# A change to a kernel

A Trainium2 kernel in Tile for eight cores. Each change is traced through the code before it is run; then its result is given, and at the end why.

## The inputs

From the reference program:

~~~python
D_MODEL = 1024
BATCH = 1
SEQ = 512
DEPTH = 2
POOL_WIDTH = D_MODEL // 4
FOURIER_WIDTH = D_MODEL // 4
ATTN_WIDTH = D_MODEL // 2
POOL_WINDOWS = (2, 4, 8, 16)
N_POOL_GROUPS = len(POOL_WINDOWS)
POOL_GROUP_DIM = POOL_WIDTH // N_POOL_GROUPS
N_FOURIER_GROUPS = 4
FOURIER_GROUP_DIM = FOURIER_WIDTH // N_FOURIER_GROUPS
ATTN_HEADS = 4
ATTN_HEAD_DIM = ATTN_WIDTH // (2 * ATTN_HEADS)
ATTN_V_DIM = 2 * ATTN_HEAD_DIM
Q_BLOCK = 128
D_FF = 2816
IN_COLS = POOL_WIDTH + FOURIER_WIDTH + 3 * ATTN_WIDTH
NORM_EPS = 1e-6
kernel_name = "hybrid_pool_fourier_diffattn_macaron_encoder"
_drawn_inputs = setup_float32
def setup_float32(seed: int = 0) -> dict:
    key = jax.random.key(0)
    ks = jax.random.split(key, 24)
    f32 = jnp.float32
    def nrm(k, shape, fan_in):
        return jax.random.normal(k, shape, f32) * (fan_in ** -0.5)
    def gain(k, shape):
        return 1.0 + 0.05 * jax.random.normal(k, shape, f32)
    return {
        "x": jax.random.normal(ks[0], (BATCH, SEQ, D_MODEL), f32),
        "ffn1_norm": gain(ks[1], (DEPTH, D_MODEL)),
        "ffn1_w_gate": nrm(ks[2], (DEPTH, D_MODEL, D_FF), D_MODEL),
        "ffn1_w_up": nrm(ks[3], (DEPTH, D_MODEL, D_FF), D_MODEL),
        "ffn1_w_down": nrm(ks[4], (DEPTH, D_FF, D_MODEL), D_FF),
        "mix_norm": gain(ks[5], (DEPTH, D_MODEL)),
        "w_in": nrm(ks[6], (DEPTH, D_MODEL, IN_COLS), D_MODEL),
        "pool_w": nrm(ks[7], (DEPTH, N_POOL_GROUPS, POOL_GROUP_DIM, POOL_GROUP_DIM), POOL_GROUP_DIM),
        "pool_scale": gain(ks[8], (DEPTH, POOL_WIDTH)),
        "fourier_w": nrm(ks[9], (DEPTH, FOURIER_WIDTH, FOURIER_WIDTH), FOURIER_WIDTH),
        "lam_q1": 0.1 * jax.random.normal(ks[10], (DEPTH, ATTN_HEAD_DIM), f32),
        "lam_k1": 0.1 * jax.random.normal(ks[11], (DEPTH, ATTN_HEAD_DIM), f32),
        "lam_q2": 0.1 * jax.random.normal(ks[12], (DEPTH, ATTN_HEAD_DIM), f32),
        "lam_k2": 0.1 * jax.random.normal(ks[13], (DEPTH, ATTN_HEAD_DIM), f32),
        "attn_head_norm": gain(ks[14], (DEPTH, ATTN_WIDTH)),
        "w_out": nrm(ks[15], (DEPTH, D_MODEL, D_MODEL), D_MODEL),
        "ffn2_norm": gain(ks[16], (DEPTH, D_MODEL)),
        "ffn2_w_gate": nrm(ks[17], (DEPTH, D_MODEL, D_FF), D_MODEL),
        "ffn2_w_up": nrm(ks[18], (DEPTH, D_MODEL, D_FF), D_MODEL),
        "ffn2_w_down": nrm(ks[19], (DEPTH, D_FF, D_MODEL), D_FF),
        "final_norm": gain(ks[20], (D_MODEL,)),
    }
def setup_float32(seed=0):
    import zlib
    import numpy as np
    out = dict(_drawn_inputs(seed))
    spreads = {}
    factors = {'lam_k1': 2.683}
    for name, (base, spread) in spreads.items():
        noise = np.random.default_rng([zlib.crc32(name.encode()), seed]).standard_normal(out[name].shape)
        drawn = base * np.exp(spread * noise) if base else spread * noise
        out[name] = __import__('jax').numpy.asarray(drawn.astype(out[name].dtype))
    for name, factor in factors.items():
        out[name] = (out[name] * factor).astype(out[name].dtype)
    return out
def setup_inputs():
    return {k: jnp.asarray(v).astype(jnp.bfloat16) for k, v in setup_float32(0).items()}
~~~

## The kernel

This version passes the check below.

~~~python
import math
import ml_dtypes
import numpy as np
import concourse.bass as bass
from concourse import mybir
F32 = mybir.dt.float32
BF = mybir.dt.bfloat16
I32 = mybir.dt.int32
AF = mybir.ActivationFunctionType
OP = mybir.AluOpType
ET = mybir.EngineType
GROUPS = [list(range(8))]
EPS = 1e-6
WINDOWS = (2, 4, 8, 16)
SLOPES = [2.0 ** (-8.0 * (i + 1) / 4) for i in range(4)]
def input_shard_spec():
    s = ("core_a", "core_b", "hbm")
    return {
        "ffn1_w_gate": (None, None, s),
        "ffn1_w_up": (None, None, s),
        "ffn1_w_down": (None, s, None),
        "ffn2_w_gate": (None, None, s),
        "ffn2_w_up": (None, None, s),
        "ffn2_w_down": (None, s, None),
    }
def _bf(a):
    return np.ascontiguousarray(a).astype(ml_dtypes.bfloat16)
def _tables():
    p = np.arange(128)
    eye = np.eye(128)
    ident = _bf(np.concatenate([eye, 0.5 * eye, np.ones((128, 128))], axis=1))
    s = np.arange(512)
    ang = 2 * np.pi * ((s[:, None] * s[None, :]) % 512) / 512
    cs = np.stack([np.cos(ang), -np.sin(ang)], 0) / math.sqrt(512)
    dft = _bf(cs.reshape(2, 4, 128, 512).transpose(2, 0, 1, 3).reshape(128, 4096))
    pool = np.zeros((4, 512, 512))
    for g, w in enumerate(WINDOWS):
        left = w // 2
        right = w - 1 - left
        for t in range(512):
            lo, hi = max(t - left, 0), min(t + right + 1, 512)
            pool[g, lo:hi, t] += 1.0 / (hi - lo)
            pool[g, t, t] -= 1.0
    band = np.zeros((4, 128, 4, 144))
    for k in range(4):
        c0, c1 = max(0, 128 * k - 8), min(512, 128 * k + 136)
        band[:, :, k, : c1 - c0] = pool[:, 128 * k : 128 * k + 128, c0:c1]
    pool = _bf(band.reshape(512, 576))
    c = np.arange(64)
    a2 = 2 * np.pi * ((c[:, None] * c[None, :]) % 64) / 64
    cc, sc = np.cos(a2) / 8.0, np.sin(a2) / 8.0
    csm = np.zeros((2, 64, 64))
    for b in range(2):
        csm[b, :, 0:32] = cc[:, 32 * b : 32 * b + 32]
        csm[b, :, 32:64] = sc[:, 32 * b : 32 * b + 32]
    csm = _bf(csm.reshape(128, 64))
    y = np.arange(1024) - 384
    win = -np.abs(p[:, None] - y[None, :]).astype(np.float32)
    bias = np.concatenate([win * sl for sl in SLOPES], axis=0).astype(np.float32)
    lam = np.zeros((2, 258), np.float32)
    for l in range(2):
        lam[l, l * 128 : (l + 1) * 128] = -1.0
        lam[l, 256] = 0.8 - 0.6 * math.exp(-0.3 * l)
        lam[l, 257] = 1.0
    return ident, dft, pool, csm, bias, lam
def kernel(tc, ins, outs):
    nc = tc.nc
    PE, ACT, DVE, SP = nc.tensor, nc.scalar, nc.vector, nc.sync
    t_id, t_dft, t_pool, t_csm, t_bias, t_lam = [
        nc.inline_tensor(a, name=n)
        for a, n in zip(_tables(), ("c_id", "c_dft", "c_pool", "c_csm", "c_bias", "c_lam"))
    ]
    rank = SP.partition_id()
    arank = ACT.partition_id()
    head, qh = rank // 2, rank % 2
    ahead, aqh = arank // 2, arank % 2
    import contextlib
    with contextlib.ExitStack() as st:
        cpool = st.enter_context(tc.sbuf_pool(name="const", bufs=1))
        wpool = st.enter_context(tc.sbuf_pool(name="work", bufs=2))
        psum = st.enter_context(tc.psum_pool(name="psum", bufs=1))
        st.enter_context(tc.manual_schedule(engines={ET.PE, ET.Activation, ET.DVE, ET.Pool, ET.SP}))
        def big(shape, dt=F32):
            return psum.tile(shape, dt, name="big", tag="big", bufs=4)
        def aux(shape, dt=F32):
            return psum.tile(shape, dt, name="aux", tag="aux", bufs=1)
        def ssum(shape, dt=F32):
            return psum.tile(shape, dt, name="ss", tag="ss", bufs=1)
        def gated(dma, on):
            if on is not None:
                tc.add_manual_dep(
                    dma.ins, on.ins.name,
                    mybir.DependencyInfo(mybir.DependencyClass.Sync, mybir.DependencyReason.DATA),
                    reason="pace",
                )
        x2 = ins["x"][0] if len(ins["x"].shape) == 3 else ins["x"]
        xo = cpool.tile([32, 2, 1024], BF, name="xo")
        ident = cpool.tile([128, 384], BF, name="ident")
        rows0 = cpool.tile([8, 128], BF, name="rows0")
        rows = cpool.tile([60, 128], BF, name="rows")
        dum = cpool.tile([1, 2], F32, name="dum")
        DVE.memset(dum[:], 0.0)
        def warm_table(func):
            ACT.activation(dum[:, 1:2], dum[:, 0:1], func)
        ACT.dma_start(out=ident[:], in_=t_id[:, :])
        SP.dma_start(out=xo[:, 0, :], in_=x2[bass.ds(rank * 32, 32), :])
        ACT.dma_start(out=rows0[:], in_=ins["ffn1_norm"][0].rearrange("(k p) -> k p", p=128))
        SP.dma_start(out=xo[:, 1, :], in_=x2[bass.ds(rank * 32 + 256, 32), :])
        nc.gpsimd.memset(rows[:], 0.0)
        warm_table(AF.Silu)
        I1 = ident[:, 0:128]
        I05 = ident[:, 128:256]
        ONES = ident[:, 256:384]
        def load_rows():
            for i, nm in enumerate(("ffn1_norm", "mix_norm", "ffn2_norm")):
                nc.gpsimd.dma_start(out=rows[i * 16 : i * 16 + 16, :], in_=ins[nm][:, :].rearrange("l (k p) -> (l k) p", p=128))
            nc.gpsimd.dma_start(out=rows[48:56, :], in_=ins["final_norm"][:].rearrange("(k p) -> k p", p=128))
        def load_rows2(on):
            gated(SP.dma_start(out=rows[56:58, :], in_=ins["attn_head_norm"][:, bass.ds(head * 128, 128)]), on)
            gated(SP.dma_start(out=rows[58:60, 0:64], in_=ins["pool_scale"][:, bass.ds(head * 64, 64)]), on)
        wg, wu, wd = {}, {}, {}
        def ffn_loads(l, f):
            wg[l, f] = cpool.tile([128, 8, 352], BF, name=f"wg{l}{f}", tag=f"wg{f}")
            wu[l, f] = cpool.tile([128, 8, 352], BF, name=f"wu{l}{f}", tag=f"wu{f}")
            wd[l, f] = cpool.tile([128, 3, 1024], BF, name=f"wd{l}{f}", tag=f"wd{f}")
            g = ins[f"ffn{f}_w_gate"][l].rearrange("(k p) c -> p k c", p=128)
            u = ins[f"ffn{f}_w_up"][l].rearrange("(k p) c -> p k c", p=128)
            d = ins[f"ffn{f}_w_down"][l]
            out = []
            for k in (0, 4):
                out.append(lambda on, k=k: gated(SP.dma_start(out=wg[l, f][:, k : k + 4, :], in_=g[:, k : k + 4, :]), on))
                out.append(lambda on, k=k: gated(SP.dma_start(out=wu[l, f][:, k : k + 4, :], in_=u[:, k : k + 4, :]), on))
            out.append(lambda on: gated(SP.dma_start(out=wd[l, f][:, 0:2, :], in_=d[0:256, :].rearrange("(k p) c -> p k c", p=128)), on))
            out.append(lambda on: gated(SP.dma_start(out=wd[l, f][0:96, 2, :], in_=d[256:352, :]), on))
            return out
        first = ffn_loads(0, 1)
        for fn in first[:2]:
            fn(None)
        win, woa, wop, wof, fw, pw = {}, {}, {}, {}, {}, {}
        def mix_alloc(l):
            win[l] = cpool.tile([128, 8, 448], BF, name=f"win{l}", tag="win")
            woa[l] = cpool.tile([128, 1024], BF, name=f"woa{l}", tag="woa")
            wop[l] = cpool.tile([64, 1024], BF, name=f"wop{l}", tag="wop")
            wof[l] = cpool.tile([128, 2, 1024], BF, name=f"wof{l}", tag="wof")
            fw[l] = cpool.tile([64, 256], BF, name=f"fw{l}", tag="fw")
            pw[l] = cpool.tile([32, 64], BF, name=f"pw{l}", tag="pw")
        def mix_loads(l):
            mix_alloc(l)
            W = ins["w_in"][l].rearrange("(k p) c -> p k c", p=128)
            WO = ins["w_out"][l]
            out = []
            for o, base, n, mul in ((128, 1024, 128, head), (0, 512, 128, head), (256, 1536, 128, head)):
                out.append(lambda on, o=o, base=base, n=n, mul=mul: gated(
                    SP.dma_start(out=win[l][:, :, o : o + n], in_=W[:, :, bass.ds(mul * n + base, n)]), on))
            def small(on):
                gated(SP.dma_start(out=win[l][:, :, 384:416], in_=W[:, :, bass.ds(rank * 32, 32)]), on)
                gated(SP.dma_start(out=win[l][:, :, 416:448], in_=W[:, :, bass.ds(rank * 32 + 256, 32)]), on)
            out.append(small)
            def wo(on):
                gated(SP.dma_start(out=fw[l][:], in_=ins["fourier_w"][l][bass.ds(head * 64, 64), :]), on)
                gated(SP.dma_start(out=pw[l][:], in_=ins["pool_w"][l].rearrange("g c d -> (g c) d")[bass.ds(rank * 32, 32), :]), on)
                gated(SP.dma_start(out=wof[l][:], in_=WO[256:512, :].rearrange("(k p) c -> p k c", p=128)), on)
            out.append(wo)
            def wo2(on):
                gated(SP.dma_start(out=wop[l][:], in_=WO[bass.ds(head * 64, 64), :]), on)
                gated(SP.dma_start(out=woa[l][:], in_=WO[bass.ds(head * 128 + 512, 128), :]), on)
            out.append(wo2)
            return out
        dft = cpool.tile([128, 2, 4, 512], BF, name="dft")
        pmat = cpool.tile([128, 4, 144], BF, name="pmat")
        csm = cpool.tile([64, 64], BF, name="csm")
        bias = cpool.tile([128, 2, 512], F32, name="bias")
        def ld_small(on):
            gated(SP.dma_start(out=csm[:], in_=t_csm[bass.ds(qh * 64, 64), :]), on)
        def ld_bias(on):
            for h in range(2):
                gated(SP.dma_start(out=bias[:, h, :], in_=t_bias[bass.ds(head * 128, 128), bass.ds((384 - 256 * h) - qh * 128, 512)]), on)
        def ld_dft(on, i):
            gated(SP.dma_start(out=dft[:, i], in_=t_dft[:, i * 2048 : (i + 1) * 2048].rearrange("p (k t) -> p k t", k=4)), on)
        def ld_pool(on):
            gated(SP.dma_start(out=pmat[:], in_=t_pool[bass.ds(head * 128, 128), :].rearrange("p (k t) -> p k t", k=4)), on)
        res = [psum.tile([128, 8, 32], F32, name=f"res{h}", bufs=1) for h in range(2)]
        gcol0 = cpool.tile([128, 8], F32, name="gcol0")
        for h in range(2):
            if h == 1:
                tp0 = ssum([128, 8], BF)
                PE.transpose(tp0[:], rows0[:], I1[0:8, 0:8])
                DVE.tensor_copy(gcol0[:], tp0[:])
            for d in range(8):
                PE.matmul(res[h][:, d, :], xo[:, h, d * 128 : (d + 1) * 128], I1[0:32, 0:32],
                          start=(d == 0), stop=(d == 7), skip_group_check=True)
        gcol = cpool.tile([128, 60], F32, name="gcol")
        def gains():
            tp = aux([128, 60], BF)
            PE.transpose(tp[:], rows[:], I1[0:60, 0:60])
            DVE.tensor_copy(gcol[:], tp[:])
            DVE.tensor_scalar(out=gcol[:, 48:56], in0=tp[:, 48:56], scalar1=0.375, scalar2=None, op0=OP.mult)
        hT = [cpool.tile([128, 8, 8, 32], BF, name=f"hT{h}") for h in range(2)]
        recv = [cpool.tile([128, 8, 256], BF, name=f"recv{h}") for h in range(2)]
        send = [cpool.tile([128, 8, 8, 32], BF, name=f"send{h}") for h in range(2)]
        class Block:
            def __init__(self, outs_):
                self.outs = outs_
                self.cm = tc.collective(replica_groups=GROUPS, shared_outs=outs_, sems=len(outs_))
                self.cc = self.cm.__enter__()
                self.left = len(outs_)
            def fire(self, i, in_ap, **kw):
                sem = self.cc.sems[i]
                inc = self.cc.remote_dma_broadcast_einops(self.outs[i], in_ap, remote_sem=sem, **kw)
                self.cc.wait_inc(sem, inc, acquire=[self.outs[i]])
                self.left -= 1
                if self.left == 0:
                    self.cm.__exit__(None, None, None)
        def keep_warm(n, dst=None):
            t = big([128, 512]) if dst is None else dst
            for _ in range(n):
                PE.matmul(t[:, 0:256], ONES, ident[:, 0:256], start=True, stop=True, skip_group_check=True)
        def flat(t):
            return t.rearrange("p a b c -> p a (b c)")
        def flat4(t):
            return t.rearrange("p a b c -> p (a b c)")
        hTq = [flat4(hT[h][:]).rearrange("p (q r k i) -> p q r k i", q=2, r=8, k=8) for h in range(2)]
        sendq = [[flat4(send[h][:])[:, q * 1024 : (q + 1) * 1024].rearrange("p (s d i) -> p s d i", s=8, d=8) for q in range(2)] for h in range(2)]
        recvq = [[recv[h][:].rearrange("p a b -> p (a b)")[:, q * 1024 : (q + 1) * 1024].rearrange("p (r f) -> p r f", r=8) for q in range(2)] for h in range(2)]
        A2A = dict(rearrange="R p S f -> S p R f")
        AG = dict(repeat="R p f -> S p R f")
        state = {}
        def open_chain(h):
            state["blk"] = Block([recv[h][:], flat(hT[h][:])])
        def fire_a2a(h, i=0):
            state["blk"].fire(i, flat(send[h][:]), **A2A)
        def reduce_in(h, scale_ap):
            def go():
                for r in range(8):
                    PE.matmul(res[h][:].rearrange("p a b -> p (a b)"), scale_ap, recv[h][:, r, :],
                              start=False, stop=(r == 7), skip_group_check=True)
            return go
        def reduce_pre(h, scale_ap):
            box = {}
            def add():
                box["t"] = wpool.tile([128, 4, 256], BF, name="radd", bufs=1)
                DVE.tensor_tensor(out=box["t"][:], in0=recv[h][:, 0:4, :], in1=recv[h][:, 4:8, :], op=OP.add)
            def go():
                for r in range(4):
                    PE.matmul(res[h][:].rearrange("p a b -> p (a b)"), scale_ap, box["t"][:, r, :],
                              start=False, stop=(r == 3), skip_group_check=True)
            return add, go
        def reduce_q(h, q, scale_ap):
            for r in range(8):
                mm = PE.matmul(res[h][:, :, q * 16 : q * 16 + 16], scale_ap, recvq[h][q][:, r, :],
                               start=False, stop=(r == 7), skip_group_check=True)
            return mm
        def rsqrt_steps(src, scale, n, eps=EPS, parts=128, ready=False):
            t = wpool.tile([128, 5, n], F32, name=f"rq{n}")
            v, y, a, b, r = (t[:parts, i] for i in range(5))
            steps = []
            if ready:
                v = src
            else:
                steps.append(lambda: DVE.tensor_scalar(out=v, in0=src, scalar1=scale, scalar2=eps, op0=OP.mult, op1=OP.add))
            steps.append(lambda: DVE.tensor_scalar(out=y.bitcast(I32), in0=v.bitcast(I32), scalar1=-0.5, scalar2=float(0x5F3759DF), op0=OP.mult, op1=OP.add))
            if n == 1:
                steps.append(lambda: DVE.tensor_scalar(out=a, in0=y, scalar1=y, scalar2=v, op0=OP.mult, op1=OP.mult))
            else:
                steps.append(lambda: DVE.tensor_tensor(out=b, in0=y, in1=y, op=OP.mult))
                steps.append(lambda: DVE.tensor_tensor(out=a, in0=b, in1=v, op=OP.mult))
            steps.append(lambda: DVE.scalar_tensor_tensor(out=b, in0=a, scalar=-10.0 / 3.0, in1=a, op0=OP.add, op1=OP.mult))
            steps.append(lambda: DVE.scalar_tensor_tensor(out=r, in0=b, scalar=5.0, in1=y, op0=OP.add, op1=OP.mult))
            return steps, r
        def rsqrt(src, scale, shape, **kw):
            steps, r = rsqrt_steps(src, scale, shape[1], **kw)
            for fn in steps:
                fn()
            return r
        rb = cpool.tile([128, 256], F32, name="rb")
        rbv = rb[:].rearrange("p (r i) -> p r i", r=8)
        def norm_pieces(h, gc, gt=None, idx=1):
            box = {}
            def p1():
                xg = wpool.tile([128, 8, 32], F32, name="xg")
                sq = wpool.tile([128, 8, 32], BF, name="sq")
                ACT.activation(sq[:], res[h][:], AF.Square)
                DVE.tensor_tensor(out=xg[:], in0=res[h][:], in1=(gt or gcol)[:, gc : gc + 8].unsqueeze(2).to_broadcast([128, 8, 32]), op=OP.mult)
                box.update(sq=sq, xg=xg)
            def p2():
                ss = ssum([128, 32])
                for d in range(8):
                    PE.matmul(ss[:], ONES, box["sq"][:, d, :], start=(d == 0), stop=(d == 7))
                rs = rsqrt(ss[:], 1.0 / 1024, [128, 32])
                hh = wpool.tile([128, 8, 32], BF, name="hh")
                DVE.scalar_tensor_tensor(out=hh[:], in0=box["xg"][:], scalar=0.375, in1=rs.unsqueeze(1).to_broadcast([128, 8, 32]), op0=OP.mult, op1=OP.mult)
                state["blk"].fire(idx, hh[:].rearrange("p a b -> p (a b)"), **AG)
            return p1, p2, box
        def gain16(gc):
            return gcol[:, gc : gc + 8].unsqueeze(2).to_broadcast([128, 8, 16])
        def norm_q(h, q, gc, idx):
            box = {}
            r_ = res[h][:, :, q * 16 : q * 16 + 16]
            def p1():
                box["xg"] = wpool.tile([128, 8, 16], F32, name="xg16")
                box["sq"] = wpool.tile([128, 8, 16], BF, name="sq16")
                ACT.activation(box["sq"][:], r_, AF.Square)
                DVE.tensor_tensor(out=box["xg"][:], in0=r_, in1=gain16(gc), op=OP.mult)
            def sums():
                ss = ssum([128, 16])
                for d in range(8):
                    PE.matmul(ss[:], ONES, box["sq"][:, d, :], start=(d == 0), stop=(d == 7))
                steps, rs = rsqrt_steps(ss[:], 1.0 / 1024, 16)
                def last_step():
                    hh = wpool.tile([128, 8, 16], BF, name="hh16")
                    DVE.scalar_tensor_tensor(out=hh[:], in0=box["xg"][:], scalar=0.375, in1=rs.unsqueeze(1).to_broadcast([128, 8, 16]), op0=OP.mult, op1=OP.mult)
                    state["blk"].fire(idx, hh[:].rearrange("p a b -> p (a b)"), **AG)
                return steps + [last_step]
            return p1, sums
        def late_q(h, gc, idx):
            box = {}
            def p1(q):
                xg = wpool.tile([128, 8, 16], BF, name="xgb16")
                DVE.tensor_tensor(out=xg[:], in0=res[h][:, :, q * 16 : q * 16 + 16], in1=gain16(gc), op=OP.mult)
                state["blk"].fire(idx + q, xg[:].rearrange("p a b -> p (a b)"), **AG)
                if q == 1:
                    box["sq"] = wpool.tile([128, 8, 32], BF, name="sq")
                    ACT.activation(box["sq"][:], res[h][:], AF.Square)
            def p2():
                ss = ssum([128, 32])
                for d in range(8):
                    PE.matmul(ss[:], ONES, box["sq"][:, d, :], start=(d == 0), stop=(d == 7))
                rs = rsqrt(ss[:], 1.0 / 1024, [128, 32])
                state["blk"].fire(idx + 2, rs, **AG)
            return p1, p2
        def late_norm(h, gc, gt=None, idx=0):
            box = {}
            def p1():
                xg = wpool.tile([128, 8, 32], BF, name="xgb")
                sq = wpool.tile([128, 8, 32], BF, name="sq")
                box["xg"] = DVE.tensor_tensor(out=xg[:], in0=res[h][:], in1=(gt or gcol)[:, gc : gc + 8].unsqueeze(2).to_broadcast([128, 8, 32]), op=OP.mult)
                state["blk"].fire(idx, xg[:].rearrange("p a b -> p (a b)"), **AG)
                ACT.activation(sq[:], res[h][:], AF.Square)
                box["sq"] = sq
            def p2():
                ss = ssum([128, 32])
                for d in range(8):
                    PE.matmul(ss[:], ONES, box["sq"][:, d, :], start=(d == 0), stop=(d == 7))
                rs = rsqrt(ss[:], 1.0 / 1024, [128, 32])
                state["blk"].fire(idx + 1, rs, **AG)
            return p1, p2, box
        ev = {"n": 0}
        def evac(out, in_):
            ev["n"] += 1
            if ev["n"] % 2:
                return DVE.tensor_copy(out, in_)
            return ACT.activation(out, in_, AF.Copy)
        state["blk"] = Block([flat(hT[0][:]), rbv, flat(hT[1][:])])
        p1, p2, box = late_norm(0, 0, gt=gcol0)
        p1()
        p2()
        for fn in first[2:4]:
            fn(box["xg"])
        p1, p2, _ = norm_pieces(1, 0, gt=gcol0, idx=2)
        p1()
        p2()
        keep_warm(5)
        load_rows()
        for fn in first[4:]:
            fn(box["xg"])
        last = {"mm": None}
        def MM(*a, **k):
            last["mm"] = PE.matmul(*a, **k)
            return last["mm"]
        ffn_act = {}
        def ffn_units(l, f, h, late=False, qin=False, qout=False):
            units = []
            act = wpool.tile([128, 3, 256], BF, name="act")
            ffn_act[0] = act
            rhs = (lambda k: hTq[h].rearrange("p q r k i -> p r q k i")[:, :, :, k, :]) if qin else (lambda k: hT[h][:, :, k, :])
            def gate(ft):
                M = 128 if ft < 2 else 96
                box = {}
                def part(which, k0):
                    def go():
                        if "pg" not in box:
                            box["pg"] = big([128, 2, 256])
                        w = (wg if which == 0 else wu)[l, f]
                        for k in range(k0, k0 + 4):
                            MM(box["pg"][:M, which, :], w[:, k, ft * 128 : ft * 128 + M], rhs(k),
                               start=(k == 0 and (which == 0 or not late)), stop=(k == 7), skip_group_check=True)
                        if which == 1 and k0 == 4:
                            sil = wpool.tile([128, 256], BF, name="sil")
                            if late:
                                gu = wpool.tile([128, 2, 256], F32, name="gu")
                                for i in range(2):
                                    DVE.scalar_tensor_tensor(out=gu[:M, i], in0=box["pg"][:M, i, :], scalar=0.375, in1=rb[:M], op0=OP.mult, op1=OP.mult)
                                g_, u_ = gu[:M, 0], gu[:M, 1]
                            else:
                                g_, u_ = box["pg"][:M, 0, :], box["pg"][:M, 1, :]
                            ACT.activation(sil[:M], g_, AF.Silu)
                            DVE.tensor_tensor(out=act[:M, ft, :], in0=sil[:M], in1=u_, op=OP.mult)
                    return go
                if late and ft == 0:
                    return [part(0, 0), part(1, 0), part(0, 4), part(1, 4)]
                return [part(0, 0), part(0, 4), part(1, 0), part(1, 4)]
            pos = {}
            def down(j, fts):
                def go():
                    if j not in pos:
                        pos[j] = (aux if j == 0 else big)([128, 2, 256])
                    po = pos[j]
                    for i in range(2):
                        d = 2 * j + i
                        for ft in fts:
                            K = 128 if ft < 2 else 96
                            MM(po[:, i, :], wd[l, f][:K, ft, d * 128 : (d + 1) * 128], act[:K, ft, :],
                               start=(ft == 0 and i == 0), stop=(ft == 2 and i == 1), skip_group_check=True)
                    if 2 not in fts:
                        return
                    dst = send[h][:, :, 2 * j : 2 * j + 2, :].rearrange("p s d i -> p d s i")
                    src = po[:].rearrange("p d (s i) -> p d s i", s=8)
                    evac(dst, src)
                return go
            def down_q(q, jj, fts):
                def go():
                    if (q, jj) not in pos:
                        pos[q, jj] = (aux if (q, jj) == (0, 0) else big)([128, 4, 128])
                    pt = pos[q, jj]
                    for i in range(4):
                        d = 4 * jj + i
                        for ft in fts:
                            K = 128 if ft < 2 else 96
                            MM(pt[:, i, :], wd[l, f][:K, ft, d * 128 : (d + 1) * 128],
                               act[:K, ft, :].rearrange("p (s i) -> p s i", s=8)[:, :, q * 16 : q * 16 + 16],
                               start=(ft == 0 and i == 0), stop=(ft == 2 and i == 3), skip_group_check=True)
                    if 2 in fts:
                        evac(sendq[h][q][:, :, 4 * jj : 4 * jj + 4, :].rearrange("p s d i -> p d s i"), pt[:].rearrange("p d (s i) -> p d s i", s=8))
                        if jj == 1:
                            state["blk"].fire(q, flat(sendq[h][q]), **A2A)
                return go
            for ft in range(3):
                units += gate(ft)
            if qout:
                return units + [down_q(0, 0, (0, 1)), down_q(0, 1, (0, 1)), down_q(1, 0, (0, 1)), down_q(0, 0, (2,)), down_q(0, 1, (2,)),
                                down_q(1, 0, (2,)), down_q(1, 1, (0, 1, 2))]
            if late:
                return units + [down(j, (0, 1)) for j in range(4)] + [down(j, (2,)) for j in range(4)]
            units += [down(0, (0, 1)), down(1, (0, 1)), down(2, (0, 1)), down(0, (2,)), down(1, (2,)), down(2, (2,)), down(3, (0, 1, 2))]
            return units
        def run(units, inserts):
            for i, u in enumerate(units):
                for fn in inserts.get(i, ()):
                    fn()
                u()
            for i in sorted(inserts):
                if i >= len(units):
                    for fn in inserts[i]:
                        fn()
        def paced(loads, positions, inserts):
            for fn, p in zip(loads, positions):
                inserts.setdefault(p, []).append(lambda fn=fn: fn(last["mm"]))
        def chain_inserts(h, sc, gc, at=(5, 7, 9), idx=1):
            p1, p2, _ = norm_pieces(h, gc, idx=idx)
            add, red = reduce_pre(h, sc)
            return {at[0]: [add], at[1]: [red, p1], at[2]: [p2]}
        lamt = cpool.tile([2, 258], F32, name="lamt")
        lv = cpool.tile([2, 4, 64], BF, name="lv")
        nlam = [cpool.tile([128, 1], F32, name=f"nlam{l}") for l in range(2)]
        w2 = [cpool.tile([96, 1024], BF, name=f"w2{l}") for l in range(2)]
        hns = cpool.tile([128, 2], F32, name="hns")
        def lam_setup():
            ACT.dma_start(out=lamt[:], in_=t_lam[:, :])
            for i, nm in enumerate(("lam_q1", "lam_k1", "lam_q2", "lam_k2")):
                ACT.dma_start(out=lv[:, i, :], in_=ins[nm][:, :])
        lsum = cpool.tile([2, 4], F32, name="lsum")
        def lam_exp():
            for i in range(2):
                lp = wpool.tile([2, 64], F32, name="lp")
                DVE.tensor_tensor(out=lp[:], in0=lv[:, 2 * i, :], in1=lv[:, 2 * i + 1, :], op=OP.mult)
                DVE.tensor_reduce(out=lsum[:, i : i + 1], in_=lp[:], axis=mybir.AxisListType.X, op=OP.add)
            ACT.activation(lsum[:, 2:4], lsum[:, 0:2], AF.Exp)
        def lam_fin():
            DVE.tensor_tensor(out=lsum[:, 0:1], in0=lsum[:, 2:3], in1=lsum[:, 3:4], op=OP.subtract)
            DVE.tensor_tensor(out=lsum[:, 1:2], in0=lsum[:, 0:1], in1=lamt[:, 256:257], op=OP.add)
            for l in range(2):
                lam_init = 0.8 - 0.6 * math.exp(-0.3 * l)
                DVE.tensor_scalar(out=hns[:, l : l + 1], in0=gcol[:, 56 + l : 57 + l], scalar1=0.375 * (1.0 - lam_init), scalar2=None, op0=OP.mult)
        def lam_spread():
            for l in range(2):
                pl = big([128, 1])
                PE.matmul(pl[:], lamt[:, l * 128 : (l + 1) * 128], lsum[:, 1:2], start=True, stop=True)
                DVE.tensor_copy(nlam[l][:], pl[:])
        pts = cpool.tile([64, 32], BF, name="pts")
        mts = cpool.tile([128, 2, 64], BF, name="mts")
        def prep_a(l):
            pt = big([64, 32], BF)
            PE.transpose(pt[:], pw[l][:], I1[0:32, 0:32])
            mt = big([128, 2, 64])
            for k in range(2):
                PE.matmul(mt[:, k, :], fw[l][:, k * 128 : (k + 1) * 128], csm[:], start=True, stop=True)
            DVE.tensor_scalar(out=pts[:], in0=pt[:], scalar1=gcol[0:64, 58 + l : 59 + l], scalar2=None, op0=OP.mult)
            DVE.tensor_copy(mts[:], mt[:])
        def prep_b(l, ns):
            for n in ns:
                pg = big([96, 512])
                for k in range(2):
                    PE.matmul(pg[0:64, :], mts[:, k, :], wof[l][:, k, n * 512 : (n + 1) * 512], start=(k == 0), stop=(k == 1))
                PE.matmul(pg[64:96, :], pts[:], wop[l][:, n * 512 : (n + 1) * 512], start=True, stop=True)
                ACT.activation(w2[l][:, n * 512 : (n + 1) * 512], pg[:], AF.Copy)
        kT = cpool.tile([128, 512], BF, name="kT")
        qT = cpool.tile([128, 2, 128], BF, name="qT")
        vu = cpool.tile([128, 4, 192], BF, name="vu")
        zT = cpool.tile([96, 512], BF, name="zT")
        oT = [cpool.tile([128, 128], BF, name=f"oT{h}") for h in range(2)]
        ppid = PE.partition_id()
        def mixer(l, early=()):
            warm_table(AF.Exp)
            hcs, S, pr, st_ = {}, {}, {}, {}
            zb = {}
            def win_k(h):
                pk = big([128, 256])
                for k in range(8):
                    MM(pk[:], win[l][:, k, 128:256], hT[h][:, :, k, :], start=(k == 0), stop=(k == 7))
                ACT.activation(kT[:, h * 256 : (h + 1) * 256], pk[:], AF.Copy)
            def win_kq(q):
                if q == 0:
                    zb["k"] = big([128, 256])
                pk = zb["k"]
                for k in range(8):
                    MM(pk[:, q * 128 : q * 128 + 128], win[l][:, k, 128:256], hTq[1][:, q, :, k, :], start=(q == 0 and k == 0), stop=(q == 1 and k == 7), skip_group_check=True)
                if q == 1:
                    ACT.activation(kT[:, 256:512].rearrange("p (r q i) -> p q r i", r=8, q=2), pk[:].rearrange("p (q r i) -> p q r i", q=2, r=8), AF.Copy)
            def win_c(h):
                hc = wpool.tile([128, 8, 256], BF, name="hc")
                DVE.tensor_copy(hc[:].rearrange("p k (r i) -> p k r i", r=8), hT[h][:].rearrange("p r k i -> p k r i"))
                hcs[h] = hc
            def win_cq(q):
                if q == 0:
                    hcs[1] = wpool.tile([128, 8, 256], BF, name="hc")
                DVE.tensor_copy(hcs[1][:].rearrange("p k (r q i) -> p k r q i", r=8, q=2)[:, :, :, q, :], hTq[1][:, q].rearrange("p r k i -> p k r i"))
            def win_q(h):
                pq = big([128, 128])
                for k in range(8):
                    if h == 0:
                        rhs = hT[0][:, bass.ds((ppid % 2) * 4, 4), k, :]
                    else:
                        rhs = hTq[1].rearrange("p q r k i -> p r q k i")[:, bass.ds((ppid % 2) * 4, 4), :, k, :]
                    MM(pq[:], win[l][:, k, 0:128], rhs, start=(k == 0), stop=(k == 7))
                ACT.activation(qT[:, h, :], pq[:], AF.Copy, scale=0.125)
            def win_v(h, t, ks=range(8)):
                if t == 0 and ks[0] == 0:
                    zb["v", h] = (ssum if h else big)([128, 2, 192])
                pv = zb["v", h]
                for k in ks:
                    MM(pv[:, t, :], hcs[h][:, k, t * 128 : t * 128 + 128], win[l][:, k, 256:448], start=(k == 0), stop=(k == 7), skip_group_check=True)
            def evac_v(h):
                DVE.tensor_copy(vu[:, 2 * h : 2 * h + 2, :], zb["v", h][:])
            def four(t0, t1, copy=True):
                if "z" not in zb:
                    zb["z"] = aux([96, 512])
                z = zb["z"]
                for a, lo, m in ((0, 160, dft[:, 0]), (32, 160, dft[:, 1]), (64, 128, None)):
                    for t in range(t0, t1):
                        c0, c1 = (0, 512) if m is not None else (max(0, 128 * t - 8), min(512, 128 * t + 136))
                        MM(z[a : a + 32, c0:c1], vu[:, t, lo : lo + 32], pmat[:, t, 0 : c1 - c0] if m is None else m[:, t, :],
                           start=(t == 0), stop=(t == 3), skip_group_check=True)
                if t1 == 4 and copy:
                    ACT.activation(zT[:], z[:], AF.Copy)
            def score(h):
                for j in range(2):
                    s = big([128, 512])
                    MM(s[:], qT[64 * j : 64 * j + 64, h, :], kT[64 * j : 64 * j + 64, :], start=True, stop=True)
                    S[h, j] = s
            def smax(h, j):
                if j == 0:
                    st_[h] = wpool.tile([128, 8], F32, name="stt")
                stt = st_[h]
                sb = wpool.tile([128, 512], F32, name=f"sb{j}")
                DVE.tensor_tensor_reduce(out=sb[:], in0=S[h, j][:], in1=bias[:, h, :], scale=-1.0, scalar=3.0e38,
                                         op0=OP.add, op1=OP.min, accum_out=stt[:, j : j + 1])
                pr[h, j, "sb"] = sb
            def sexp(h, j):
                stt = st_[h]
                sb = pr[h, j, "sb"]
                p = wpool.tile([128, 512], BF, name=f"p{j}")
                ACT.activation(p[:], sb[:], AF.Exp, bias=stt[:, j : j + 1], scale=-1.0, accum_out=stt[:, 2 + j : 3 + j])
                pr[h, j] = p
            def pre_coef(h):
                stt = st_[h]
                return [
                    lambda: DVE.tensor_scalar(out=stt[:, 6:7], in0=stt[:, 2:3], scalar1=nlam[l][:], scalar2=None, op0=OP.mult),
                    lambda: DVE.tensor_scalar(out=stt[:, 7:8], in0=stt[:, 2:3], scalar1=stt[:, 2:3], scalar2=EPS, op0=OP.mult, op1=OP.mult),
                ]
            def coef(h):
                stt = st_[h]
                cd = wpool.tile([128, 128], BF, name="cd")
                pr[h, "d"] = cd
                return [
                    lambda: DVE.reciprocal(stt[:, 4:5], stt[:, 3:4]),
                    lambda: DVE.tensor_scalar(out=cd[:], in0=I1, scalar1=stt[:, 6:7], scalar2=stt[:, 4:5], op0=OP.mult, op1=OP.mult),
                ]
            def ptr(h, j):
                if j == 0:
                    pr[h, "t"] = (aux if h else big)([128, 4, 128])
                for t in range(4):
                    MM(pr[h, "t"][:, t, :], pr[h, j][:, t * 128 : (t + 1) * 128], I1 if j == 0 else pr[h, "d"][:],
                       start=(j == 0 and t == 0), stop=(j == 1 and t == 3), skip_group_check=True)
            def pcopy(h):
                pT = wpool.tile([128, 4, 128], BF, name="pT")
                ACT.activation(pT[:], pr[h, "t"][:], AF.Copy)
                pr[h, "T"] = pT
            def pv(h):
                if h == 0:
                    pr["o"] = ssum([128, 4, 128])
                o = pr["o"][:, h, :]
                for t in range(4):
                    MM(o, pr[h, "T"][:, t, :], vu[:, t, 0:128], start=(t == 0), stop=(t == 3), skip_group_check=True)
            def osq(h):
                sq = wpool.tile([128, 128], F32, name="osq")
                pr[h, "ss"] = wpool.tile([128, 1], F32, name="oss")
                ACT.activation(sq[:], pr["o"][:, h, :], AF.Square, accum_out=pr[h, "ss"][:])
            def onorm(h, fill=(), hold=False):
                stt = st_[h]
                v = wpool.tile([128, 1], F32, name="ov")
                DVE.tensor_scalar(out=v[:], in0=pr[h, "ss"][:], scalar1=1.0 / 128, scalar2=stt[:, 7:8], op0=OP.mult, op1=OP.add)
                steps, rr = rsqrt_steps(v[:], None, 1, ready=True)
                on = wpool.tile([128, 128], BF, name="on")
                pr[h, "n"] = on
                steps.append(lambda: DVE.tensor_scalar(out=on[:], in0=pr["o"][:, h, :], scalar1=rr, scalar2=None, op0=OP.mult))
                fill = list(fill)
                if hold:
                    pr[h, "last"] = steps.pop()
                for fn in steps:
                    if fill:
                        fill.pop(0)()
                    fn()
            def osel(h):
                ot = pr["o"][:, 2 + h, :]
                MM(ot, pr[h, "n"][:], I1, start=True, stop=True, skip_group_check=True)
                ACT.activation(oT[h][:], ot, AF.Copy)
            po = {}
            def wout_lin(h, js):
                for j in js:
                    po[h, j] = big([128, 2, 256])
                    for i in range(2):
                        d = 2 * j + i
                        MM(po[h, j][:, i, :], w2[l][:, d * 128 : (d + 1) * 128], zT[:, h * 256 : (h + 1) * 256],
                           start=(i == 0), stop=False, skip_group_check=True)
            def wout_att(h, js):
                for j in js:
                    for i in range(2):
                        d = 2 * j + i
                        MM(po[h, j][:, i, bass.ds((ppid % 2) * 128, 128)], woa[l][:, d * 128 : (d + 1) * 128], oT[h][:], start=False, stop=(i == 1), skip_group_check=True)
                    (DVE.tensor_copy if j == 3 else ACT.copy)(send[h][:, :, 2 * j : 2 * j + 2, :].rearrange("p s d i -> p d s i"), po[h, j][:].rearrange("p d (s i) -> p d s i", s=8))
            def wout_lin_q(q):
                for jj in range(2):
                    po[q, jj] = big([128, 4, 128])
                    for i in range(4):
                        d = 4 * jj + i
                        MM(po[q, jj][:, i, :], w2[l][:, d * 128 : (d + 1) * 128], zT[:, 0:256].rearrange("p (r q i) -> p q r i", r=8, q=2)[:, q],
                           start=(i == 0), stop=False, skip_group_check=True)
            def wout_att_q(q):
                for jj in range(2):
                    for i in range(4):
                        d = 4 * jj + i
                        MM(po[q, jj][:, i, bass.ds((ppid % 2) * 64, 64)], woa[l][:, d * 128 : (d + 1) * 128], oT[0][:].rearrange("p (r q i) -> p q r i", r=4, q=2)[:, q],
                           start=False, stop=(i == 3), skip_group_check=True)
                    dst = sendq[0][q][:, :, 4 * jj : 4 * jj + 4, :].rearrange("p s d i -> p d s i")
                    src = po[q, jj][:].rearrange("p d (s i) -> p d s i", s=8)
                    if jj:
                        ACT.activation(dst, src, AF.Copy)
                    else:
                        DVE.tensor_copy(dst, src)
                state["blk"].fire(q, flat(sendq[0][q]), **A2A)
            if l == 0:
                lam_exp()
            win_c(0)
            win_k(0)
            for fn in early:
                fn(last["mm"])
            prep_a(l)
            if l == 0:
                lam_fin()
            DVE.tensor_scalar(out=woa[l][:], in0=woa[l][:], scalar1=hns[:, l : l + 1], scalar2=None, op0=OP.mult)
            win_q(0)
            reduce_q(1, 0, I05)
            n0 = norm_q(1, 0, l * 8 + 16, 2)
            n1 = norm_q(1, 1, l * 8 + 16, 3)
            n0[0]()
            win_v(0, 0, range(4))
            s0 = n0[1]()
            win_v(0, 0, range(4, 8))
            for fn in s0[:3]:
                fn()
            reduce_q(1, 1, I05)
            n1[0]()
            for fn in s0[3:4]:
                fn()
            win_v(0, 1, range(4))
            s1 = n1[1]()
            win_v(0, 1, range(4, 8))
            for a, b in ((4, 0), (5, 1), (6, 2)):
                s0[a]()
                s1[b]()
            for fn in s1[3:]:
                fn()
            evac_v(0)
            prep_b(l, (0, 1))
            if l == 0:
                lam_spread()
            win_cq(0)
            win_kq(0)
            win_cq(1)
            win_kq(1)
            nxt = ffn_loads(l, 2)
            for fn in nxt:
                fn(last["mm"])
            win_q(1)
            score(0)
            smax(0, 0)
            sexp(0, 0)
            smax(0, 1)
            sexp(0, 1)
            score(1)
            smax(1, 0)
            sexp(1, 0)
            win_v(1, 0)
            win_v(1, 1)
            state["blk"] = Block([recvq[0][0], recvq[0][1], flat(hTq[0][:, 0]), flat(hTq[0][:, 1]), rbv, recv[1][:], flat(hT[1][:])])
            ptr(0, 0)
            pa, pb = pre_coef(0)
            for fn in [pa] + coef(0) + [pb]:
                fn()
            four(0, 1)
            evac_v(1)
            smax(1, 1)
            ptr(0, 1)
            four(1, 2)
            pcopy(0)
            four(2, 3)
            pv(0)
            four(3, 4, False)
            osq(0)
            sexp(1, 1)
            four(4, 4)
            onorm(0, pre_coef(1) + coef(1))
            keep_warm(12)
            osel(0)
            wout_lin_q(0)
            wout_att_q(0)
            wout_lin_q(1)
            wout_att_q(1)
            ptr(1, 0)
            ptr(1, 1)
            pcopy(1)
            wout_lin(1, (0, 1))
            pv(1)
            osq(1)
            p1, p2 = late_q(0, l * 8 + 32, 2)
            idle = pr[1, "t"][:].rearrange("p a b -> p (a b)")
            reduce_q(0, 0, I1)
            p1(0)
            onorm(1, hold=True)
            wout_lin(1, (2, 3))
            reduce_q(0, 1, I1)
            p1(1)
            pr[1, "last"]()
            keep_warm(8, idle)
            osel(1)
            p2()
            keep_warm(1, idle)
            wout_att(1, range(4))
            warm_table(AF.Silu)
            fire_a2a(1, 5)
        lam_setup()
        outg = cpool.tile([32, 8, 1024], BF, name="outg")
        def open_quarters(outs_):
            state["blk"] = Block([recvq[1][0], recvq[1][1]] + outs_)
        for l in range(2):
            ins_ = {}
            if l == 0:
                ml = mix_loads(0)
                paced(ml[:4] + [load_rows2], (0, 1, 2, 3, 4), ins_)
            else:
                ins_ = chain_inserts(1, I05, l * 8)
                paced(ml[3:], (2, 2, 3), ins_)
            ins_.setdefault(12, []).append(lambda: open_chain(0))
            run(ffn_units(l, 1, 0, late=(l == 0)), ins_)
            fire_a2a(0)
            ins_ = {5: [gains]} if l == 0 else {}
            for k, v in chain_inserts(0, I05, l * 8 + 16).items():
                ins_.setdefault(k, []).extend(v)
            early = []
            if l == 0:
                paced([ml[4], ml[5], ld_small], (2, 3, 3), ins_)
                early = [ld_bias, lambda on: ld_dft(on, 0), lambda on: ld_dft(on, 1), ld_pool]
            ins_.setdefault(12, []).append(lambda: open_quarters([flat(hTq[1][:, 0]), flat(hTq[1][:, 1])]))
            run(ffn_units(l, 1, 1, qout=True), ins_)
            mixer(l, early)
            ins_ = chain_inserts(1, I1, l * 8 + 32, idx=6, at=(6, 8, 10))
            if l == 0:
                ins_[12] = [lambda: open_chain(0)]
                paced(ffn_loads(1, 1), (2, 3, 4, 5, 6, 7), ins_)
            else:
                def open_last():
                    state["blk"] = Block([recv[0][:], outg[:]])
                ins_[12] = [open_last]
            run(ffn_units(l, 2, 0, late=True, qin=True), ins_)
            fire_a2a(0)
            if l == 0:
                ins_ = chain_inserts(0, I05, 8)
                ml = mix_loads(1)
                paced(ml[:3], (2, 2, 3), ins_)
                ins_.setdefault(12, []).append(lambda: open_chain(1))
                run(ffn_units(l, 2, 1), ins_)
                fire_a2a(1)
        o2 = outs[0][0] if len(outs[0].shape) == 3 else outs[0]
        outd = [cpool.tile([32, 8, 512], BF, name=f"outd{q}") for q in range(2)]
        def fin_a(h, t0, n):
            sq = wpool.tile([128, 8, n], BF, name=f"fsq{n}")
            xg = wpool.tile([128, 8, n], BF, name=f"fxg{n}")
            r_ = res[h][:, :, t0 : t0 + n]
            ACT.activation(sq[:], r_, AF.Square)
            DVE.tensor_tensor(out=xg[:], in0=r_, in1=gcol[:, 48:56].unsqueeze(2).to_broadcast([128, 8, n]), op=OP.mult)
            return sq, xg
        def fin_b1(sq, xg, n):
            ss = ssum([n, 1])
            for d in range(8):
                PE.matmul(ss[:], sq[:, d, :], ONES[:, 0:1], start=(d == 0), stop=(d == 7))
            tf = [big([n, 5, 128], BF), big([n, 3, 128], BF)]
            for d in range(8):
                PE.transpose(tf[d // 5][:, d % 5, :], xg[:, d, :], I1)
            return tf, ss
        def fin_b2(ss, n):
            return rsqrt(ss[:], 1.0 / 1024, [n, 1], parts=n)
        def fin_b3(tf, rs2, n):
            ho = wpool.tile([n, 1024], BF, name=f"ho{n}", bufs=1 if n == 32 else 2)
            ACT.activation(ho[:, 640:1024], tf[1][:].rearrange("p a b -> p (a b)"), AF.Copy, scale=rs2)
            dv = DVE.tensor_scalar(out=ho[:, 0:640], in0=tf[0][:].rearrange("p a b -> p (a b)"), scalar1=rs2, scalar2=None, op0=OP.mult)
            return ho, dv
        fbox = {}
        def fin_0a():
            reduce_in(0, I05)()
            fbox["a"] = fin_a(0, 0, 32)
        def fin_0():
            tf, ss = fin_b1(*fbox["a"], 32)
            ho, _ = fin_b3(tf, fin_b2(ss, 32), 32)
            state["blk"].fire(1, ho[:], **AG)
        run(ffn_units(1, 2, 1, qout=True), {6: [fin_0a], 8: [fin_0], 12: [lambda: open_quarters([outd[0][:], outd[1][:]])]})
        for q in range(2):
            mm = reduce_q(1, q, I05)
        gated(SP.dma_start(out=o2[0:256, :].rearrange("(r i) d -> i r d", r=8), in_=outg[:]), mm)
        sq, xg = fin_a(1, 0, 32)
        ss = ssum([32, 1])
        for d in range(8):
            PE.matmul(ss[:], sq[:, d, :], ONES[:, 0:1], start=(d == 0), stop=(d == 7))
        tf = [big([32, 4, 128], BF) for _ in range(2)]
        for d in range(8):
            PE.transpose(tf[d // 4][:, d % 4, :], xg[:, d, :], I1)
        rs = fin_b2(ss, 32)
        for q in range(2):
            hd = wpool.tile([32, 512], BF, name="hd")
            src = tf[q][:].rearrange("p a b -> p (a b)")
            if q == 0:
                DVE.tensor_scalar(out=hd[:], in0=src, scalar1=rs, scalar2=None, op0=OP.mult)
            else:
                ACT.activation(hd[:], src, AF.Copy, scale=rs)
            state["blk"].fire(2 + q, hd[:], **AG)
        for q in range(2):
            SP.dma_start(out=o2[256:512, q * 512 : (q + 1) * 512].rearrange("(r i) d -> i r d", r=8), in_=outd[q][:])
~~~

## The check

Each version is built for the chip and then run in the instruction-level simulator with its race detector on. The run must end, and the outputs must be finite and agree with the reference within bounds. A version can fail by a data race, a semaphore race, a deadlock, NaN or inf, wrong values, a read of memory that it has not written, or a refusal by the build. The simulator fills memory that was never written with NaN and refuses most reads of bytes that still belong to an earlier tile. Tile gives a tile its slot at its first write; tiles of one tag take their slots in the order in which the code first writes them, while other ready work may be reordered; a deadlock over slots is found when the kernel is built. The race detector takes semaphore waits and drains, with what follows from them, as order. Queue order serves between TensorE's matmuls and transposes, except in the row-tile case below; on another engine it does not order a compute instruction's write after an earlier compute instruction's read, whatever the distance. It also counts as data races, when nothing orders them, two engines on one PSUM bank and 32-partition quadrant, reads included; two matmuls from different row tiles of one tiling mode into one bank and quadrant; and two Pool instructions in which different Q7 cores both read or both write the same 16 partitions, the cores being counted from each operand's start partition. A wait on an engine's compute instruction covers its earlier compute instructions. Most reads of SBUF or PSUM bytes last written under another tensor's name are refused, padding included.

## Change 1, to the kernel above

~~~diff
--- before.py
+++ after.py
@@ -322,7 +322,7 @@
                     box["sq"] = wpool.tile([128, 8, 32], BF, name="sq")
                     ACT.activation(box["sq"][:], res[h][:], AF.Square)
             def p2():
-                ss = ssum([128, 32])
+                ss = aux([128, 32])
                 for d in range(8):
                     PE.matmul(ss[:], ONES, box["sq"][:, d, :], start=(d == 0), stop=(d == 7))
                 rs = rsqrt(ss[:], 1.0 / 1024, [128, 32])
~~~

### Trace

1. Single hunk, in `late_q.p2`: `ss = ssum([128, 32])` becomes `ss = aux([128, 32])`. The tile moves from tag "ss" (bufs=1) to tag "aux" (bufs=1). Shape, dtype, the eight `ONES` matmuls, the `rsqrt` and the fire with `idx + 2` are unchanged.

2. Space. PSUM holds `res0` and `res1` (2 banks), "big" with 4, "aux" with 1 and "ss" with 1, which is 8 of 8 banks. A [128, 32] fp32 tile is 128 bytes per partition, padded to one bank, and "aux" already holds [128, 4, 128] fp32 tiles of 2048 bytes. No bank is added or enlarged.

3. Operand legality. TensorE writes `ss[:]` in PSUM and DVE reads it in the first step of `rsqrt_steps`, one PSUM input with fp32 data. The start flag is set at d=0 and stop at d=7, one group alone in its bank. All 32 columns are written before the read. This is legal.

4. Who uses `late_q`? Only `mixer`: `p1, p2 = late_q(0, l * 8 + 32, 2)`, once per layer, first at l=0. The other norm helpers keep `ssum`.

5. Which tiles hold the single "aux" slot in `mixer`? First `z`, from `four(0, 1)`, whose last reader is the ACT copy to `zT` in `four(4, 4)`. Then `ptr(1, 0)` makes `pr[1, "t"] = (aux if h else big)([128, 4, 128])`, with h=1, so it takes "aux". Its matmuls run in `ptr(1, 0)` and `ptr(1, 1)`, and `pcopy(1)` reads it on ACT. The takeover from `z` has all of `z`'s accessors earlier in the code, so that step is sound.

6. Does `pr[1, "t"]` end at `pcopy(1)`? No: `idle = pr[1, "t"][:].rearrange("p a b -> p (a b)")` keeps it in use. The order is `pr[1, "last"]()`, `keep_warm(8, idle)`, `osel(1)`, `p2()`, `keep_warm(1, idle)`, `wout_att(1, range(4))`. The eight warm matmuls come before `p2`, and one more, `PE.matmul(t[:, 0:256], ONES, ident[:, 0:256], ...)` with t=`idle`, comes after it.

7. What does the new `ss` need at its first write? The d=0 matmul of `p2` must get the only "aux" slot, which is free only once `pr[1, "t"]` is released. A release depends on every accessor of the tile, thus also on the ninth warm matmul, in `keep_warm(1, idle)`.

8. Could that ninth matmul go ahead of `ss`? It has no data dependence on `p2`: its operands are `ONES` and `ident`. Both are TensorE instructions, though, and the kernel opens `tc.manual_schedule(engines={ET.PE, ET.Activation, ET.DVE, ET.Pool, ET.SP})`, which names PE. Taken as its name says, PE keeps the written order: `p2`'s matmuls first, the warm matmul after. The inside of `manual_schedule` is not printed, which leaves a small doubt about reordering.

9. Running it for l=0: PE reaches the d=0 matmul of `ss` with the one slot owned by `pr[1, "t"]`. The release waits for the ninth warm matmul, which is queued behind d=0..7 on the same engine. The cycle has two members on one in-order queue, so nothing outside can break it. In the version before, `ss` took the "ss" slot, whose owner `pr["o"]` has its last access in `osel(1)`, before `p2()`; there no cycle existed.

10. Could the builder instead let the warm matmul overwrite `ss`? The release is computed from all accessors of the tile, so the slot is not handed over early; a stale write into the bank, or a race with DVE's read, is not reached.

11. Remaining uses of "aux": later `down(0, ...)` or `down_q(0, 0, ...)` in `ffn_units` take the slot after `mixer`. Their first writes come after both `ss` and `idle` are finished in the code, so they add no second cycle. `onorm` and `osel` on `pr["o"]` are untouched, and the "ss" tag merely sees one user fewer.

12. Weighing: the one fault is the slot cycle between `p2`'s `ss` and the trailing `keep_warm(1, idle)`, certain if PE follows the written order and found while slots are assigned at build, before any value is computed. The forecast is a deadlock; only a scheduler that moved the ninth warm matmul forward would avoid it.

Verdict before the run: it deadlocks (chance of passing: 6 in 100).

### Result

The version deadlocked.

~~~text
concourse.bass_interp.DeadlockException: Deadlock detected!
Tile aux_948 (needed by I-949, InstMatmult from kernel.py::327) is waiting for a slot of tag 'aux' (without tag= or offset=, a tile's tag is its name) of pool 'psum' (bufs=1); all of that tag's slots are held by aux_873.
If the tiles on a line above must be live at the same time, raise bufs= for their tag or give some of them another tag.
Core 0, ins I-950, InstMatmult from kernel.py::327 deadlocked waiting for instruction I-949, InstMatmult from kernel.py::327 to start in instruction I-950
Core 0, ins I-951, InstMatmult from kernel.py::327 deadlocked waiting for instruction I-950, InstMatmult from kernel.py::327 to start in instruction I-951
Core 0, ins I-958, InstTensorScalarPtr from kernel.py::260 deadlocked waiting for instruction I-956, InstMatmult from kernel.py::327 to complete in instruction I-958
Core 0, ins I-959, InstTensorScalarPtr from kernel.py::261 deadlocked waiting for instruction I-958, InstTensorScalarPtr from kernel.py::260 to complete in instruction I-959
Core 0, ins I-960, InstTensorTensor from kernel.py::265 deadlocked waiting for instruction I-959, InstTensorScalarPtr from /o
~~~

## Trying a fix

Steps 7 and 9 found this cycle: aux_948 is the new `ss`, I-949 at line 327 its d=0 matmul, and aux_873 likely `pr[1, "t"]`; lines 260 to 265 wait downstream and the message is cut. The repair tried here puts `idle`'s last access before `p2`.

~~~diff
--- before.py
+++ after.py
@@ -764,6 +764,6 @@
             keep_warm(8, idle)
             osel(1)
+            keep_warm(1, idle)
             p2()
-            keep_warm(1, idle)
             wout_att(1, range(4))
             warm_table(AF.Silu)
~~~

All nine warm matmuls and the copy in `pcopy(1)` now precede `ss`, so its slot can be released. The next "aux" tile is `down(0, ...)`'s, written after `rsqrt` has read `ss`. Bank count stays at 8 and no value depends on the warm matmuls. The send order is unchanged. The remaining risk is a second fault hidden behind the deadlock; none is visible in the slot order of either layer. Chance of passing: 94 in 100.

The patched version passed the check.

The run confirms that moving `keep_warm(1, idle)` ahead of `p2()` removes the slot cycle; the patched version was not run on a chip. The patch cures the fault for the check and keeps `ss` in tag "aux". It gives up the warm matmul between the sums of `p2` and `wout_att`. Keeping it there with a tile of tag "ss", free after `osel(1)`, is another place to mend, but no run tested that.

## Why change 1 failed

The deciding rule is Tile's: a tile's release depends on all its accessors, here those through the view `idle` too. With one slot in the tag, no access to the old tile may come after the new tile's first write on an engine that keeps the written order.

On a chip. The build stops while the instructions are being ordered, so no program exists and nothing reaches a chip.

The trace in hindsight. The forecast came from the right cause. Steps 6, 7 and 9 decided it, and they hold. Step 8 rested on the unprinted inside of `manual_schedule`; the deadlock settles that the later matmul was not moved ahead of `p2`. The message gives no source line for `aux_873`; that it is `pr[1, "t"]` follows from the written order of the tag's tiles, and the patched version, which only moves an access to that tile, bears it out. The run of the patched version showed no second fault.

To carry over. When a tile moves to another tag with bufs=1, find the tag's current owner and its last access, through views such as `idle` too: an access written after the new tile's first write on the same in-order engine closes a cycle, and so does an access on another engine that has to wait, directly or through other instructions, for that first write.
